# Final RMSNorm tail: an earlier first mean square, and output scaling re-split between the vector and scalar engines

A Trainium2 kernel in raw Bass, reviewed for correctness before it was run.

## The reference

~~~python
import jax
import jax.numpy as jnp
from jax import lax
import numpy as np
D_MODEL = 1024
BATCH = 1
SEQ = 256
DEPTH = 2
HEAD_DIM = 64
ROPE_THETA = 10000.0
NORM_EPS = 1e-6
Q_BLOCK = 128
D_FF = 2816
A_HEADS = 4
IDX_HEADS = 4
IDX_DIM = 64
DSA_TOPK_MAX = 256
B_HEADS = 4
MOBA_BLOCK = 256
MOBA_TOPK = 3
C_HEADS = 8
C_GROUPS = 2
C_REP = C_HEADS // C_GROUPS
CMP_BLOCK = 32
CMP_STRIDE = 16
CMP_HIDDEN = 128
SLC_BLOCK = 64
SLC_TOPN = 16
WINDOW = 512
FORCE_SCORE = 1e30
N_BRANCH = 3
A_WIDTH = A_HEADS * HEAD_DIM
B_WIDTH = B_HEADS * HEAD_DIM
C_WIDTH = C_HEADS * HEAD_DIM
IN_SIZES = (A_WIDTH, 2 * HEAD_DIM, IDX_HEADS * IDX_DIM, IDX_DIM, IDX_HEADS, 3 * B_WIDTH, C_WIDTH, 6 * C_GROUPS * HEAD_DIM, 3 * C_HEADS, N_BRANCH * D_MODEL)
IN_COLS = sum(IN_SIZES)
kernel_name = 'hybrid_dsa_moba_nsa_macaron'
def _rmsnorm(x, g):
    xf = x.astype(jnp.float32)
    y = xf * lax.rsqrt(jnp.mean(xf * xf, axis=-1, keepdims=True) + NORM_EPS)
    return (y * g.astype(jnp.float32)).astype(x.dtype)
def _swiglu(x, w_gate, w_up, w_down):
    return (jax.nn.silu(x @ w_gate) * (x @ w_up)) @ w_down
def _rope(x, pos):
    half = x.shape[-1] // 2
    inv = ROPE_THETA ** (-jnp.arange(half, dtype=jnp.float32) / half)
    ang = pos.astype(jnp.float32)[:, None] * inv[None, :]
    cos = jnp.cos(ang)[:, None, :]
    sin = jnp.sin(ang)[:, None, :]
    xf = x.astype(jnp.float32)
    x1, x2 = xf[..., :half], xf[..., half:]
    return jnp.concatenate([x1 * cos - x2 * sin, x1 * sin + x2 * cos], axis=-1).astype(x.dtype)
def _masked_softmax(s, mask):
    s = jnp.where(mask, s.astype(jnp.float32), -jnp.inf)
    m = jnp.max(s, axis=-1, keepdims=True)
    m = jnp.where(jnp.isfinite(m), m, 0.0)
    p = jnp.exp(s - m)
    den = jnp.sum(p, axis=-1, keepdims=True)
    return p / jnp.where(den > 0, den, 1.0)
def _qslice(a, q0):
    return lax.dynamic_slice_in_dim(a, q0, Q_BLOCK, axis=1)
def _sweep(fn, T):
    out = lax.map(fn, jnp.arange(T // Q_BLOCK))
    nC, B, Qb, H, dh = out.shape
    return jnp.transpose(out, (1, 0, 2, 3, 4)).reshape(B, nC * Qb, H * dh)
def _dsa_attention(q, k, v, iq, ik, iw):
    T = q.shape[1]
    topk = min(DSA_TOPK_MAX, T // 4)
    kpos = jnp.arange(T)
    idx_scale = (IDX_HEADS * IDX_DIM) ** -0.5
    scale = HEAD_DIM ** -0.5
    gather = jax.vmap(lambda a, i: a[i])
    def block(c):
        q0 = c * Q_BLOCK
        tq = q0 + jnp.arange(Q_BLOCK)
        logits = jnp.einsum('bqhe,bse->bqhs', _qslice(iq, q0), ik)
        score = jnp.einsum('bqh,bqhs->bqs', _qslice(iw, q0).astype(jnp.float32), jax.nn.relu(logits).astype(jnp.float32)) * idx_scale
        score = jnp.where(kpos[None, None, :] <= tq[None, :, None], score, -jnp.inf)
        _, sel = lax.top_k(score, topk)
        k_sel = gather(k, sel)
        v_sel = gather(v, sel)
        s = jnp.einsum('bqhd,bqkd->bqhk', _qslice(q, q0), k_sel) * scale
        p = _masked_softmax(s, (sel <= tq[None, :, None])[:, :, None, :])
        return jnp.einsum('bqhk,bqkd->bqhd', p.astype(v.dtype), v_sel)
    return _sweep(block, T)
def _moba_attention(q, k, v):
    B, T, H, dh = q.shape
    scale = dh ** -0.5
    nb = max(-(-T // MOBA_BLOCK), MOBA_TOPK + 1)
    pad = ((0, 0), (0, nb * MOBA_BLOCK - T), (0, 0), (0, 0))
    kp = jnp.pad(k, pad)
    vp = jnp.pad(v, pad)
    kb = kp.reshape(B, nb, MOBA_BLOCK, H, dh)
    kmean = jnp.mean(kb.astype(jnp.float32), axis=2)
    kbh = jnp.transpose(kb, (0, 3, 1, 2, 4))
    vbh = jnp.transpose(vp.reshape(B, nb, MOBA_BLOCK, H, dh), (0, 3, 1, 2, 4))
    bi = jnp.arange(B)[:, None, None, None]
    hi = jnp.arange(H)[None, None, :, None]
    blk = jnp.arange(nb)
    def block(c):
        q0 = c * Q_BLOCK
        tq = q0 + jnp.arange(Q_BLOCK)
        own = q0 // MOBA_BLOCK
        qc = _qslice(q, q0)
        gate = jnp.einsum('bqhd,bnhd->bqhn', qc.astype(jnp.float32), kmean)
        gate = jnp.where(blk < own, gate, -jnp.inf)
        _, sel = lax.top_k(gate, MOBA_TOPK)
        k_sel = kbh[bi, hi, sel]
        v_sel = vbh[bi, hi, sel].reshape(B, Q_BLOCK, H, MOBA_TOPK * MOBA_BLOCK, dh)
        s_sel = jnp.einsum('bqhd,bqhjsd->bqhjs', qc, k_sel).reshape(B, Q_BLOCK, H, MOBA_TOPK * MOBA_BLOCK)
        m_sel = jnp.repeat(sel < own, MOBA_BLOCK, axis=-1)
        k_own = lax.dynamic_slice_in_dim(kp, own * MOBA_BLOCK, MOBA_BLOCK, axis=1)
        v_own = lax.dynamic_slice_in_dim(vp, own * MOBA_BLOCK, MOBA_BLOCK, axis=1)
        s_own = jnp.einsum('bqhd,bshd->bqhs', qc, k_own)
        m_own = (own * MOBA_BLOCK + jnp.arange(MOBA_BLOCK))[None, :] <= tq[:, None]
        s = jnp.concatenate([s_sel, s_own], axis=-1) * scale
        mask = jnp.concatenate([m_sel, jnp.broadcast_to(m_own[None, :, None, :], (B, Q_BLOCK, H, MOBA_BLOCK))], axis=-1)
        p = _masked_softmax(s, mask).astype(v.dtype)
        n_sel_keys = MOBA_TOPK * MOBA_BLOCK
        return (jnp.einsum('bqhm,bqhmd->bqhd', p[..., :n_sel_keys], v_sel)
                + jnp.einsum('bqhs,bshd->bqhd', p[..., n_sel_keys:], v_own))
    return _sweep(block, T)
def _compress(kv, pos_emb, w1, w2):
    B, T, G, dh = kv.shape
    nc = (T - CMP_BLOCK) // CMP_STRIDE + 1
    idx = jnp.arange(nc)[:, None] * CMP_STRIDE + jnp.arange(CMP_BLOCK)[None, :]
    blk = kv[:, idx] + pos_emb[:, None, :]
    flat = jnp.transpose(blk, (0, 1, 3, 2, 4)).reshape(B, nc, G, CMP_BLOCK * dh)
    return jax.nn.gelu(flat @ w1) @ w2
def _nsa_attention(q_raw, q_rot, k_cmp, v_cmp, k_slc, v_slc, k_win, v_win, gates):
    B, T = q_raw.shape[0], q_raw.shape[1]
    G, R, dh = C_GROUPS, C_REP, HEAD_DIM
    scale = dh ** -0.5
    nc = k_cmp.shape[1]
    ns = T // SLC_BLOCK
    n_sel = min(SLC_TOPN, ns)
    cmp_start = jnp.arange(nc) * CMP_STRIDE
    cmp_last = cmp_start + CMP_BLOCK - 1
    slc_start = jnp.arange(ns) * SLC_BLOCK
    overlap = ((cmp_start[:, None] < slc_start[None, :] + SLC_BLOCK) & (slc_start[None, :] <= cmp_last[:, None])).astype(jnp.float32)
    blk = jnp.arange(ns)
    k_sb = jnp.transpose(k_slc.reshape(B, ns, SLC_BLOCK, G, dh), (0, 3, 1, 2, 4))
    v_sb = jnp.transpose(v_slc.reshape(B, ns, SLC_BLOCK, G, dh), (0, 3, 1, 2, 4))
    wpad = ((0, 0), (WINDOW, 0), (0, 0), (0, 0))
    k_wp = jnp.pad(k_win, wpad)
    v_wp = jnp.pad(v_win, wpad)
    win_off = jnp.arange(WINDOW + Q_BLOCK) - WINDOW
    bi = jnp.arange(B)[:, None, None, None]
    gi = jnp.arange(G)[None, None, :, None]
    def block(c):
        q0 = c * Q_BLOCK
        tq = q0 + jnp.arange(Q_BLOCK)
        qn = _qslice(q_raw, q0).reshape(B, Q_BLOCK, G, R, dh)
        qr = _qslice(q_rot, q0).reshape(B, Q_BLOCK, G, R, dh)
        s_c = jnp.einsum('bqgrd,bngd->bqgrn', qn, k_cmp) * scale
        p_c = _masked_softmax(s_c, (cmp_last[None, :] <= tq[:, None])[None, :, None, None, :])
        o_c = jnp.einsum('bqgrn,bngd->bqgrd', p_c.astype(v_cmp.dtype), v_cmp)
        imp = jnp.einsum('bqgrn,nj->bqgj', p_c, overlap)
        jq = tq // SLC_BLOCK
        adm = blk[None, :] <= jq[:, None]
        forced = (blk[None, :] == 0) | (blk[None, :] == jq[:, None]) | (blk[None, :] == jq[:, None] - 1)
        score = jnp.where(adm[None, :, None, :], imp, -jnp.inf)
        score = jnp.where((adm & forced)[None, :, None, :], FORCE_SCORE, score)
        _, sel = lax.top_k(score, n_sel)
        k_sel = k_sb[bi, gi, sel]
        v_sel = v_sb[bi, gi, sel].reshape(B, Q_BLOCK, G, n_sel * SLC_BLOCK, dh)
        s_s = jnp.einsum('bqgrd,bqgjsd->bqgrjs', qr, k_sel).reshape(B, Q_BLOCK, G, R, n_sel * SLC_BLOCK) * scale
        kpos = (sel[..., None] * SLC_BLOCK + jnp.arange(SLC_BLOCK)).reshape(B, Q_BLOCK, G, n_sel * SLC_BLOCK)
        p_s = _masked_softmax(s_s, (kpos <= tq[None, :, None, None])[:, :, :, None, :])
        o_s = jnp.einsum('bqgrm,bqgmd->bqgrd', p_s.astype(v_slc.dtype), v_sel)
        k_wc = lax.dynamic_slice_in_dim(k_wp, q0, WINDOW + Q_BLOCK, axis=1)
        v_wc = lax.dynamic_slice_in_dim(v_wp, q0, WINDOW + Q_BLOCK, axis=1)
        kpos_w = q0 + win_off
        diff = tq[:, None] - kpos_w[None, :]
        mask_w = (diff >= 0) & (diff < WINDOW) & (kpos_w[None, :] >= 0)
        s_w = jnp.einsum('bqgrd,bkgd->bqgrk', qr, k_wc) * scale
        p_w = _masked_softmax(s_w, mask_w[None, :, None, None, :])
        o_w = jnp.einsum('bqgrk,bkgd->bqgrd', p_w.astype(v_win.dtype), v_wc)
        g = _qslice(gates, q0).reshape(B, Q_BLOCK, G, R, 3)
        o = g[..., 0:1] * o_c + g[..., 1:2] * o_s + g[..., 2:3] * o_w
        return o.reshape(B, Q_BLOCK, C_HEADS, dh)
    return _sweep(block, T)
def setup_inputs(seed: int = 0) -> dict:
    key = jax.random.key(seed)
    k = jax.random.split(key, 22)
    L, D = DEPTH, D_MODEL
    def nrm(kk, shape, fan_in):
        return jax.random.normal(kk, shape, jnp.float32) * (fan_in ** -0.5)
    def gain(kk, shape):
        return 1.0 + 0.05 * jax.random.normal(kk, shape, jnp.float32)
    cmp_in = CMP_BLOCK * HEAD_DIM
    return {
        'x': jax.random.normal(k[0], (BATCH, SEQ, D), jnp.float32),
        'ffn1_norm': gain(k[1], (L, D)),
        'ffn1_w_gate': nrm(k[2], (L, D, D_FF), D),
        'ffn1_w_up': nrm(k[3], (L, D, D_FF), D),
        'ffn1_w_down': nrm(k[4], (L, D_FF, D), D_FF),
        'mix_norm': gain(k[5], (L, D)),
        'w_in': nrm(k[6], (L, D, IN_COLS), D),
        'cmp_pos_k': 0.1 * jax.random.normal(k[7], (L, CMP_BLOCK, HEAD_DIM), jnp.float32),
        'cmp_w1_k': nrm(k[8], (L, cmp_in, CMP_HIDDEN), cmp_in),
        'cmp_w2_k': nrm(k[9], (L, CMP_HIDDEN, HEAD_DIM), CMP_HIDDEN),
        'cmp_pos_v': 0.1 * jax.random.normal(k[10], (L, CMP_BLOCK, HEAD_DIM), jnp.float32),
        'cmp_w1_v': nrm(k[11], (L, cmp_in, CMP_HIDDEN), cmp_in),
        'cmp_w2_v': nrm(k[12], (L, CMP_HIDDEN, HEAD_DIM), CMP_HIDDEN),
        'w_branch_a': nrm(k[13], (L, A_WIDTH, D), A_WIDTH),
        'w_branch_b': nrm(k[14], (L, B_WIDTH, D), B_WIDTH),
        'w_branch_c': nrm(k[15], (L, C_WIDTH, D), C_WIDTH),
        'w_out': nrm(k[16], (L, D, D), D),
        'ffn2_norm': gain(k[17], (L, D)),
        'ffn2_w_gate': nrm(k[18], (L, D, D_FF), D),
        'ffn2_w_up': nrm(k[19], (L, D, D_FF), D),
        'ffn2_w_down': nrm(k[20], (L, D_FF, D), D_FF),
        'final_norm': gain(k[21], (D,)),
    }
def reference(x, ffn1_norm, ffn1_w_gate, ffn1_w_up, ffn1_w_down, mix_norm, w_in,
              cmp_pos_k, cmp_w1_k, cmp_w2_k, cmp_pos_v, cmp_w1_v, cmp_w2_v,
              w_branch_a, w_branch_b, w_branch_c, w_out,
              ffn2_norm, ffn2_w_gate, ffn2_w_up, ffn2_w_down, final_norm):
    B, T, D = x.shape
    pos = jnp.arange(T)
    cuts = np.cumsum(IN_SIZES)[:-1].tolist()
    for l in range(DEPTH):
        x = x + 0.5 * _swiglu(_rmsnorm(x, ffn1_norm[l]), ffn1_w_gate[l], ffn1_w_up[l], ffn1_w_down[l])
        h = _rmsnorm(x, mix_norm[l])
        a_q, a_kv, i_q, i_k, i_w, b_qkv, c_q, c_kv, c_g, m_g = jnp.split(h @ w_in[l], cuts, axis=-1)
        a_q = _rope(a_q.reshape(B, T, A_HEADS, HEAD_DIM), pos)
        a_k = _rope(a_kv[..., None, :HEAD_DIM], pos)[:, :, 0]
        a_v = a_kv[..., HEAD_DIM:]
        i_q = _rope(i_q.reshape(B, T, IDX_HEADS, IDX_DIM), pos)
        i_k = _rope(i_k[:, :, None, :], pos)[:, :, 0]
        y_a = _dsa_attention(a_q, a_k, a_v, i_q, i_k, i_w) @ w_branch_a[l]
        b_qkv = b_qkv.reshape(B, T, 3, B_HEADS, HEAD_DIM)
        y_b = _moba_attention(_rope(b_qkv[:, :, 0], pos), _rope(b_qkv[:, :, 1], pos), b_qkv[:, :, 2]) @ w_branch_b[l]
        c_q = c_q.reshape(B, T, C_HEADS, HEAD_DIM)
        c_kv = c_kv.reshape(B, T, 6, C_GROUPS, HEAD_DIM)
        k_cmp = _compress(c_kv[:, :, 0], cmp_pos_k[l], cmp_w1_k[l], cmp_w2_k[l])
        v_cmp = _compress(c_kv[:, :, 1], cmp_pos_v[l], cmp_w1_v[l], cmp_w2_v[l])
        c_gates = jax.nn.sigmoid(c_g.reshape(B, T, C_HEADS, 3))
        y_c = _nsa_attention(c_q, _rope(c_q, pos), k_cmp, v_cmp,
                             _rope(c_kv[:, :, 2], pos), c_kv[:, :, 3],
                             _rope(c_kv[:, :, 4], pos), c_kv[:, :, 5], c_gates) @ w_branch_c[l]
        g = jax.nn.sigmoid(m_g.reshape(B, T, N_BRANCH, D))
        x = x + (g[:, :, 0] * y_a + g[:, :, 1] * y_b + g[:, :, 2] * y_c) @ w_out[l]
        x = x + 0.5 * _swiglu(_rmsnorm(x, ffn2_norm[l]), ffn2_w_gate[l], ffn2_w_up[l], ffn2_w_down[l])
    return _rmsnorm(x, final_norm)
_drawn_inputs = setup_inputs
def setup_inputs(seed=0):
    import zlib
    import numpy as np
    out = dict(_drawn_inputs(seed))
    spreads = {}
    factors = {'cmp_pos_k': 8.0}
    for name, (base, spread) in spreads.items():
        noise = np.random.default_rng([zlib.crc32(name.encode()), seed]).standard_normal(out[name].shape)
        drawn = base * np.exp(spread * noise) if base else spread * noise
        out[name] = jnp.asarray(drawn.astype(out[name].dtype))
    for name, factor in factors.items():
        out[name] = (out[name] * factor).astype(out[name].dtype)
    return out
~~~

## The kernel before

This version passed the check below.

Parts that the change does not touch are left out, as marked.

~~~python
from contextlib import ExitStack
import numpy as np
import concourse.bass as bass
from concourse import mybir
F32 = mybir.dt.float32
F32R = mybir.dt.float32r
BF16 = mybir.dt.bfloat16
ALU = mybir.AluOpType
ACT = mybir.ActivationFunctionType
AX_X = mybir.AxisListType.X
ds = bass.ds
P = 128
SEQ, D, DFF, DEPTH = 256, 1024, 2816, 2
NT = SEQ // P
KD = D // P
HD = 64
EPS = 1e-6
ATT_SCALE = HD ** -0.5
IDX_SCALE = (4 * HD) ** -0.5
TOPK = SEQ // 4
NCMP, CMP_STRIDE, CMP_BLOCK = 15, 16, 32
CPAD = 16
BIG = 1e30
FILL = -3.0e38
TAKEN = -3.4e38
A_Q, A_K, A_V, I_Q, I_K, I_W = 0, 256, 320, 384, 640, 704
B_Q, B_K, B_V, C_Q = 708, 964, 1220, 1476
C_KC, C_VC, C_KS, C_VS, C_KW, C_VW, C_G, M_G = 1988, 2116, 2244, 2372, 2500, 2628, 2756, 2780
NPROJ = M_G
LASTU = NPROJ - 5 * 512
SLAB = 2048
FSTEP = 256
NSTEP = DFF // FSTEP
FFN_SLABS = 3 * NSTEP
MIX_SLABS = 33
LAYER_SLABS = 2 * FFN_SLABS + MIX_SLABS
M_LAST = ((10, 0, 3), (11, 3, 3), (12, 6, 2))
M_BR, M_WO = 25, 29
QBLK = {"A": 0, "I": 2, "B": 4, "R": 6}
KBLK = {"A": 0, "I": 1, "B": 2, "S": 4, "W": 6}
NQB, NKB, NRB = 10, 8, 18
ROPE = {
# ... lines 43 to 49 left out
FILLS = [((0, 1), ("qs", 0), ("qs", 1)), ((2, 3), ("k", 0), ("q", 2)), ((4, 5), ("q", 3), ("k", 1)),
# ... lines 51 to 53 left out
NFILL = len(FILLS) + 2
T1 = 5
SCORE_ORDER = [(1, 0), (0, 1), (3, 0), (2, 1), (1, 1), (0, 0), (3, 1), (2, 0)]
PAIRS = ["I", "C", "B", "S0", "W0", "S1", "W1", "A"]
ENDS = ["B", "W0", "W1", "A"]
SLOTS = [0, 1, 2, 3, 4, 5, 6, None, 7, None]
def pair_at(e):
    return SLOTS[e] if 0 <= e < len(SLOTS) else None
LAST_ORDER = [0, 2, 1, 3]
V_STEPS = 220
SETUP_WARM, SETUP_G = 1, 18
def build(nc, x_in, ffn1_w_gate, ffn1_w_up, ffn1_w_down, w_in, cmp_w1_k, cmp_w2_k, cmp_w1_v, cmp_w2_v,
# ... lines 66 to 68 left out
    with ctx:
        def sb(name, shape, dt=F32):
            return ctx.enter_context(nc.sbuf_tensor(name, shape, dt))
        def sem(name):
            return ctx.enter_context(nc.semaphore(name))
# ... lines 74 to 106 left out
        rtmp = prob[:, 0, 0:NT * 8 * HD].rearrange("p (t h c) -> p t h c", t=NT, h=8)
        xg = gr[:, D:3 * D].rearrange("p (m c) -> p m c", m=4)
        last_ms = sb("last_ms", [P, 2 * NT])
        warm = sb("warm", [P, 1])
# ... lines 111 to 123 left out
        mhalf = sb("mhalf", [P, NT])
        rstd = sb("rstd", [P, NT])
        hrstd = sb("hrstd", [P, NT])
        work = sb("work", [P, 384])
# ... lines 128 to 140 left out
        ps = ctx.enter_context(nc.psum_tensor("ps", [P, 8, 512], F32))
# ... lines 142 to 199 left out
        out_done = sem("out_done")
        last_rstd = sem("last_rstd")
        xg_done = sem("xg_done")
        scaled_out = [sem(f"scaled_out{m}") for m in range(4)]
        at_step = {}
        def ends(l, f):
# ... lines 206 to 237 left out
        def heads_of(pair):
            if pair == "A":
                return QBLK["A"], KBLK["A"], 0, lambda h: A_V, A_Q
            if pair == "I":
                return QBLK["I"], KBLK["I"], 0, None, None
            if pair == "B":
                return QBLK["B"], KBLK["B"], 1, lambda h: B_V + h * HD, B_Q
# ... lines 245 to 247 left out
        PT_FILLS = [(0, 0), (1, 0), (1, 1)]
# ... lines 249 to 252 left out
        PT_LAYER = fills_before(len(PAIRS))
        HID_T, K_OUT, V_OUT = slice(256, 320), slice(320, 352), slice(352, 416)
# ... lines 255 to 267 left out
        PT_ACT = 1 + 2 * (len(PAIRS) - 2)
# ... lines 269 to 299 left out
        TABLE_DMAS = 5
        def out_part(m):
            half, t = LAST_ORDER[m] // 2, LAST_ORDER[m] % 2
            return out[0, t * P:(t + 1) * P, half * 512:half * 512 + 512]
        block = ctx.enter_context(nc.Block())
        @block.vector
        def _(dve):
            count = [0]
            def step(ins, name=None):
                count[0] += 1
                ins.then_inc(v_step, 1)
                if name is not None:
                    at_step[name] = count[0]
            def own(l):
# ... lines 314 to 322 left out
            def prep(l, n, banks, blocks=range(4)):
                for k in [2 * b + j for b in blocks for j in range(2)]:
# ... lines 325 to 327 left out
                    nc.vector.scalar_tensor_tensor(ht_lo[:, k, :], src, gain(l, n, k),
                                                   ht_hi[:, k, :].bitcast(F32), ALU.mult,
                                                   ALU.subtract).then_inc(htl, 1)
            def residual(l, n, bank0, factor, last_slab, banks=None):
                for g in range(4):
                    if g == 2 and banks:
# ... lines 334 to 345 left out
            def products(l, f, i):
                r = l * 2 + f
                for t in range(NT):
# ... lines 349 to 351 left out
                    bank = t + (first_bank(f) if isinstance(i, int) and i == 0 else 0)
                    nc.vector.scalar_tensor_tensor(act[:, t, :], ps[:, bank, FSTEP:2 * FSTEP], rstd[:, t:t + 1],
                                                   sg[:, t, :], ALU.mult, ALU.mult).then_inc(act_done, 1)
            def act_rest(l, f, i):
# ... lines 356 to 410 left out
            def fill_out(l, f):
                dve.wait_ge(fill_ps, l * NFILL + f + 1)
                copy_fill(lambda o, i, k: step(nc.vector.tensor_scalar(o, i, k, None, ALU.mult)), f)
                at_step["fill", f] = count[0]
            def cmp_windows(l):
# ... lines 416 to 428 left out
            def hidden(l):
# ... lines 430 to 439 left out
                own(l)
                step(nc.vector.tensor_scalar(hid[:, 0:32], hid2[:, 0:32], 0.5, None, ALU.mult))
                for g in range(2):
                    hv = hid2[:, 32 + g * CPAD:32 + (g + 1) * CPAD].unsqueeze(1).broadcast_to([P, 4, CPAD])
                    step(nc.vector.tensor_scalar(hid_v[:, 4 * g:4 * g + 4, :], hv, 0.5, None, ALU.mult),
                         ("hidden",))
            def compressed_out(l):
# ... lines 447 to 468 left out
            def scaled(l, e, t):
# ... lines 470 to 487 left out
                for h in range(4):
                    pv = prob_view(b, t)[:, h, :]
                    rd = rden[:, b, 4 * t + h:4 * t + h + 1]
                    if pair in "AB":
                        ins = nc.vector.tensor_scalar(pv, pv, rd, None, ALU.mult)
                    else:
                        g, br = int(pair[1]), 1 if pair[0] == "S" else 2
# ... lines 495 to 544 left out
            def mixer(l):
                S = FFN_SLABS
# ... lines 547 to 574 left out
                for e in range(len(SLOTS)):
                    k, before = pair_at(e), pair_at(e - 1)
                    if e > 0 and k is not None:
                        maxima(l, k)
                    if before is not None and before >= 2:
                        dve.wait_ge(pt_ps, l * PT_LAYER + fills_before(before) + 2)
                        dve.wait_ge(o_ps, l * 6 + products_to(before - 1))
# ... lines 582 to 586 left out
                    if e == 1:
                        index_scores(l, 1)
                    if e > 0 and k is not None:
                        scaled(l, k, 0)
                    if k == len(PAIRS) - 1:
                        scaled(l, k, 1)
                    if e > 0:
                        convert(l, S + 17 + e)
                    if k is not None and 1 < k < len(PAIRS) - 1:
                        scaled(l, k, 1)
                    for _ in range(rounds[e]):
                        select_round(l, done)
                        done += 1
                assert done == 8
                heads_rest(l, 2)
                heads_rest(l, 3)
                convert(l, S + 27)
                branch_out(l, 1, 0)
                convert(l, S + 28)
                branch_out(l, 2, 1, range(0, 2))
                convert(l, S + 29)
                branch_out(l, 2, 1, range(2, 4))
                branch_out(l, 0, 2, range(0, 3))
                turned_rest(l, 0)
                turned_rest(l, 1)
                branch_out(l, 0, 2, range(3, 4))
                convert(l, S + 30)
                for n in range(2, 4):
                    turned_rest(l, n)
                for m in range(31, 34):
                    convert(l, S + m)
                residual(l, 1, 0, 1.0, S + 32, (4, 5))
            def mean_square(t):
                dve.wait_ge(ssq_done, 3 * DEPTH * NT + 2 * t + 2)
                nc.vector.scalar_tensor_tensor(msq[:, t:t + 1], last_ms[:, 2 * t:2 * t + 1], EPS,
                                               last_ms[:, 2 * t + 1:2 * t + 2], ALU.add, ALU.add)\
                    .then_inc(last_rstd, 1)
            dve.sem_inc(lo_done, 3)
            dve.wait_ge(setup_pe, 1)
            nc.vector.tensor_copy(cols[:, :], ps[:, 0, 0:112]).then_inc(setup_v, 1)
            dve.wait_ge(setup_g, SETUP_G)
            convert(0, 0)
            for l in range(DEPTH):
                count[0] = 0
                ffn(l, 0)
                mixer(l)
                ffn(l, 1)
                assert count[0] == V_STEPS, count[0]
            gf = gr[:, 0:D]
            dve.wait_ge(setup_w, 16)
            n_last = ((DEPTH - 1) * 3 + 2) * 3
            for m, g in enumerate(LAST_ORDER):
                half, t = g // 2, g % 2
                c = slice(half * 512, half * 512 + 512)
                xv = x[:, t, c]
                if m < 3:
                    dve.wait_ge(sub_out, n_last + m + 1)
                else:
                    wait_used(dve, DEPTH - 1, LAYER_SLABS - 1)
                nc.vector.scalar_tensor_tensor(xv, ps[:, 4 + g, :], 0.5, xv, ALU.mult, ALU.add).then_inc(x_new, 1)
                if m < 3:
                    dve.wait_ge(x_new, 3 * DEPTH * 4 + m + 1)
                    nc.vector.tensor_tensor(xg[:, m, :], xv, gf[:, c], ALU.mult).then_inc(xg_done, 1)
                if m == 2:
                    mean_square(0)
                    for h in range(2):
                        dve.wait_ge(last_rstd, 2)
                        nc.vector.tensor_scalar(xg[:, h, :], xg[:, h, :], rstd[:, 0:1], None, ALU.mult)\
                            .then_inc(scaled_out[h], 1)
            mean_square(1)
            dve.wait_ge(last_rstd, 4)
            nc.vector.scalar_tensor_tensor(xg[:, 3, :], x[:, 1, 512:D], rstd[:, 1:2], gf[:, 512:D], ALU.mult,
                                           ALU.mult).then_inc(scaled_out[3], 1)
        @block.gpsimd
        def _(pool):
            n = [0]
            def step(ins):
                n[0] += 1
                ins.then_inc(setup_g, 1)
            def own():
                pool.wait_ge(setup_g, n[0])
            step(nc.gpsimd.memset(mhalf[:, :], -0.5))
            assert n[0] == SETUP_WARM
            step(nc.gpsimd.memset(ident[:, :], 0.0))
            step(nc.gpsimd.memset(ident_b[:, :], 0.0))
            own()
            for m in (ident, ident_b):
                step(nc.gpsimd.affine_select(out=m[:, :], in_=m[:, :], compare_op=ALU.not_equal, fill=1.0, base=0,
                                             pattern=[[-1, P]], channel_multiplier=1))
            step(nc.gpsimd.memset(cmask[:, :, :], 0.0))
            step(nc.gpsimd.memset(cmask_b[:, :, :], 0.0))
            step(nc.gpsimd.memset(kmask_b[:, :, :], 0.0))
            step(nc.gpsimd.memset(valid[:, :], 1.0))
            step(nc.gpsimd.memset(hsel[:, :], 1.0))
            step(nc.gpsimd.memset(kc_t[:, :, :, :], 0.0))
            own()
            for m, fill in ((cmask, FILL), (cmask_b, -BIG)):
                step(nc.gpsimd.affine_select(out=m[:, :, :], in_=m[:, :, :], compare_op=ALU.is_ge, fill=fill, base=0,
                                             pattern=[[P, NT], [-1, SEQ]], channel_multiplier=1))
            step(nc.gpsimd.affine_select(out=kmask_b[:, :, :], in_=kmask_b[:, :, :], compare_op=ALU.is_ge, fill=-BIG,
                                         base=1 - CMP_BLOCK, pattern=[[P, NT], [-CMP_STRIDE, CPAD]],
                                         channel_multiplier=1))
            step(nc.gpsimd.affine_select(out=valid[:, :], in_=valid[:, :], compare_op=ALU.is_ge, fill=0.0,
                                         base=1 - CMP_BLOCK, pattern=[[P, NT]], channel_multiplier=1))
            step(nc.gpsimd.affine_select(out=hsel[:, :], in_=hsel[:, :], compare_op=ALU.is_ge, fill=0.0,
                                         base=0, pattern=[[-CPAD, 8]], channel_multiplier=1))
            own()
            step(nc.gpsimd.affine_select(out=hsel[:, :], in_=hsel[:, :], compare_op=ALU.is_ge, fill=0.0,
                                         base=CPAD - 1, pattern=[[CPAD, 8]], channel_multiplier=-1))
            step(nc.gpsimd.tensor_tensor(fold[:, :], ident[:, 0:64], ident[:, 64:P], ALU.add))
            assert n[0] == SETUP_G, n[0]
            pool.wait_ge(x_loaded, 16)
            pool.sem_inc(x_new, 4)
            def norm(p):
                pool.wait_ge(ssq_done, p * NT + NT)
                apart(pool)
                nc.gpsimd.tensor_scalar(msq[:, :], ssq[:, :], 1.0 / D, EPS, ALU.mult, ALU.add).then_inc(rstd_ready, 1)
                pool.wait_ge(rstd_ready, p * 3 + 1)
                nc.gpsimd.tensor_tensor(rstd[:, :], msq[:, :], mhalf[:, :], ALU.pow).then_inc(rstd_ready, 1)
                pool.wait_ge(rstd_ready, p * 3 + 2)
                apart(pool)
                nc.gpsimd.tensor_scalar(hrstd[:, :], rstd[:, :], 0.5, None, ALU.mult).then_inc(rstd_ready, 1)
            for l in range(DEPTH):
                norm(l * 3)
                norm(l * 3 + 1)
                for w in range(6):
                    for t in range(NT):
                        pool.wait_ge(gate_t, l * 12 + 2 * w + t + 1)
                        apart(pool)
                        gv = gate[:, t, w // 2, (w % 2) * 512:(w % 2 + 1) * 512]
                        nc.gpsimd.tensor_scalar(gv, gv, 0.5, 0.5, ALU.mult, ALU.add).then_inc(gate_ready, 1)
# ... lines 718 to 723 left out
            for t in range(NT):
                pool.wait_ge(last_rstd, 2 * t + 1)
                nc.gpsimd.tensor_tensor(rstd[:, t:t + 1], msq[:, t:t + 1], mhalf[:, t:t + 1], ALU.pow)\
                    .then_inc(last_rstd, 1)
        @block.scalar
        def _(eng):
# ... lines 730 to 734 left out
            def convert(l, s, w=SLAB):
# ... lines 736 to 738 left out
                n = slot(s)
                nc.scalar.activation(whi[:, n, 0:w], raw[:, n, 0:w], ACT.Copy).then_inc(hi_done, 1)
            def squares(p):
                for t in range(NT):
                    nc.scalar.activation(p_t[:, t, :].bitcast(BF16), x[:, t, :], ACT.Square,
                                         accum_out=ssq[:, t:t + 1]).then_inc(ssq_done, 1)
            def prep(l, n, banks, blocks=range(4)):
                for k in [2 * b + j for b in blocks for j in range(2)]:
                    eng.wait_ge(xt_ps, (l * 3 + n) * 4 + k // 2 + 1)
                    src = ps[:, banks[(k // 2) % 2], (k % 2) * SEQ:(k % 2 + 1) * SEQ]
                    nc.scalar.activation(ht_hi[:, k, :], src, ACT.Copy,
                                         scale=gain(l, n, k)).then_inc(hth, 1)
                if 3 in blocks:
                    squares(l * 3 + n)
            def silu(l, f, i, first):
                r, s0 = l * 2 + f, f * (FFN_SLABS + MIX_SLABS)
                wait_used(eng, l, s0 + 1 if first else s0 + 3 * i if isinstance(i, int) else (i, s0))
                for t in range(NT):
                    if not first:
                        eng.wait_ge(act_done, r * (2 * NSTEP) + i * 2 + t - 1)
                    nc.scalar.activation(sg[:, t, :], ps[:, t + (first_bank(f) if first else 0), 0:FSTEP], ACT.Silu,
                                         scale=rstd[:, t:t + 1]).then_inc(silu_done, 1)
            def act_round(l, f, i):
                eng.wait_ge(at_ps, (l * 2 + f) * NSTEP + i + 1)
                nc.scalar.activation(act_parts(i)[0], ps[:, 2, :], ACT.Copy).then_inc(ath, 1)
            def ffn(l, f):
                n, s0 = 2 * f, f * (FFN_SLABS + MIX_SLABS)
# ... lines 766 to 792 left out
            def project_out(l, u):
                w = 512 if u < 5 else LASTU
                wait_used(eng, l, FFN_SLABS + (2 * u + 1 if u < 5 else 12))
                for t in range(NT):
                    nc.scalar.activation(pr[:, t, u * 512:u * 512 + w], ps[:, 2 * (u % 2) + t, 0:w], ACT.Copy,
                                         scale=rstd[:, t:t + 1]).then_inc(proj_done, 1)
            def gates(l, w):
                wait_used(eng, l, FFN_SLABS + 14 + 2 * w)
                for t in range(NT):
                    nc.scalar.activation(gate[:, t, w // 2, (w % 2) * 512:(w % 2 + 1) * 512], ps[:, t, :], ACT.Tanh,
                                         scale=hrstd[:, t:t + 1]).then_inc(gate_t, 1)
            def exps(l, e, before=None):
                pair, b = PAIRS[e], e % 2
                if pair == "I":
                    eng.wait_ge(sc_ps, l * len(PAIRS) + e + 1)
                    for t in range(NT):
                        o = prob_view(b, t).rearrange("p (j e) c -> p j e c", e=2)
                        ins = nc.scalar.activation(o, score_views(t), ACT.Relu, scale=IDX_SCALE)
                    ins.then_inc(exp_done, 1)
                    return
# ... lines 813 to 819 left out
                for t in range(NT):
                    if t == 1:
                        wait_step(eng, l, ("max", e, 1))
                        if before is not None and before >= 2:
                            prob_out(l, before, 2)
                    for h in range(4):
# ... lines 826 to 829 left out
            def prob_out(l, e, f):
                eng.wait_ge(pt_ps, l * PT_LAYER + fills_before(e) + f + 1)
                if PAIRS[e] == "C":
                    nc.scalar.activation(pc_t, ps[:, pt_bank(e, f), 0:SEQ], ACT.Copy).then_inc(pt_a, 1)
                    return
                if e > 2:
                    eng.wait_ge(o_ps, l * 6 + products_to(e - 1))
                nc.scalar.activation(p_t[:, f, :], ps[:, pt_bank(e, f), :], ACT.Copy).then_inc(pt_a, 1)
            def heads_out(l, n):
                eng.wait_ge(o_ps, l * 6 + products_to(PAIRS.index(ENDS[n])))
# ... lines 840 to 842 left out
                nc.scalar.activation(hi[:, :, :].rearrange("p j c -> p (j c)"), ps[:, heads_bank(n), :],
                                     ACT.Copy).then_inc(heads_hi, 1)
            def turned(l, n):
                k, bank = 2 * n, 4 + n
                eng.wait_ge(ot_ps, l * 4 + n + 1)
                nc.scalar.activation(ht_hi[:, k:k + 2, :].rearrange("p k c -> p (k c)"), ps[:, bank, :],
                                     ACT.Copy).then_inc(ot_h, 1)
            def mixer(l):
                S = FFN_SLABS
# ... lines 852 to 860 left out
                for f in range(0, NFILL, 2):
                    if f == T1 + 1:
                        convert(l, S + 14)
                        eng.wait_ge(proj_done, l * 12 + 12)
                        nc.scalar.activation(cgt[:, :, :], pr[:, :, C_G:C_G + 24], ACT.Tanh,
                                             scale=0.5).then_inc(cg_done, 1)
                    eng.wait_ge(fill_ps, l * NFILL + f + 1)
                    copy_fill(lambda o, i, k: copied.append(nc.scalar.activation(o, i, ACT.Copy, scale=k)), f)
                    copied.pop().then_inc(fill_a, 1)
                    copied.clear()
                convert(l, S + 15)
                convert(l, S + 16)
                gates(l, 0)
                exps(l, 0)
                wait_step(eng, l, ("gelu arg",))
                nc.scalar.activation(hid3[:, :], hid2[:, :], ACT.Tanh, scale=0.7978845608028654).then_inc(gelu_t, 1)
                convert(l, S + 17)
                for e in range(len(SLOTS)):
                    k, before = pair_at(e), pair_at(e - 1)
                    if e in (2, 4, 6, 8):
                        gates(l, e // 2)
                    if before:
                        prob_out(l, before, 0)
                    if e == 4:
                        heads_out(l, 0)
                    if e == 6:
                        heads_out(l, 1)
                    if e > 0:
                        convert(l, S + 17 + e)
                    if k:
                        exps(l, k, before)
                    elif before:
                        prob_out(l, before, 2)
                gates(l, 5)
                heads_out(l, 2)
                heads_out(l, 3)
                for m in range(27, 30):
                    convert(l, S + m)
                for n in range(2):
                    turned(l, n)
                convert(l, S + 30)
                for n in range(2, 4):
                    turned(l, n)
                for m in range(31, 35):
                    convert(l, S + m)
            def warm_up():
                nc.scalar.activation(warm[:, :], mhalf[:, 0:1], ACT.Silu).then_inc(warmed, 1)
            copied = []
            eng.wait_ge(setup_g, SETUP_WARM)
            warm_up()
            convert(0, 0)
            for dst, src in tables[1:]:
                eng.dma_start(dst, src).then_inc(tables_in, 16)
            for l in range(DEPTH):
                ffn(l, 0)
                mixer(l)
                ffn(l, 1)
            for m, g in enumerate(LAST_ORDER):
                half, t = g // 2, g % 2
                eng.wait_ge(x_new, 3 * DEPTH * 4 + m + 1)
                nc.scalar.activation(p_t[:, t, half * 256:(half + 1) * 256].bitcast(BF16),
                                     x[:, t, half * 512:(half + 1) * 512], ACT.Square, scale=D ** -0.5,
                                     accum_out=last_ms[:, m:m + 1]).then_inc(ssq_done, 1)
            eng.wait_ge(last_rstd, 4)
            eng.wait_ge(xg_done, 3)
            nc.scalar.activation(xg[:, 2, :], xg[:, 2, :], ACT.Copy, scale=rstd[:, 1:2]).then_inc(scaled_out[2], 1)
            eng.wait_ge(scaled_out[2], 1)
            eng.dma_start(out_part(2), xg[:, 2, :]).then_inc(out_done, 16)
        @block.tensor
        def _(pe):
            def three(o, xh, xl, wh, wl, start, stop):
                nc.tensor.matmul(o, xh, wh, start=start, stop=False)
                nc.tensor.matmul(o, xh, wl, start=False, stop=False)
                return nc.tensor.matmul(o, xl, wh, start=False, stop=stop)
            def ready(l, s):
                wait_hi(pe, l, s)
                wait_lo(pe, l, s)
            def prep(l, n, banks, blocks=range(4)):
                for b in blocks:
                    pe.wait_ge(x_new, (l * 3 + n) * 4 + 2 * (b // 2) + 2)
                    if b >= 2:
                        pe.wait_ge(htl, (l * 3 + n) * KD + 2 * (b - 1))
                    for j in range(2):
                        for t in range(NT):
                            ins = nc.tensor.transpose(ps[:, banks[b % 2], j * SEQ + t * P:j * SEQ + (t + 1) * P],
                                                      x[:, t, (2 * b + j) * P:(2 * b + j + 1) * P], ident[:, :])
                    ins.then_inc(xt_ps, 1)
            def wide(l, s, k0, nk, banks, width, kstart, kstop, first=False, n=0, halfway=None, at=2):
                ready(l, s)
                wv = whi[:, slot(s), 0:nk * width].rearrange("p (k c) -> p k c", k=nk)
                wr = wlo[:, slot(s), 0:nk * width].rearrange("p (k c) -> p k c", k=nk)
                for kk in range(nk):
                    k = k0 + kk
                    if halfway and kk == at:
                        halfway()
                    if first:
                        pe.wait_ge(htl, (l * 3 + n) * KD + k + 1)
                    for t in range(NT):
                        ins = three(ps[:, banks[t], 0:width], ht_hi[:, k, t * P:(t + 1) * P],
                                    ht_lo[:, k, t * P:(t + 1) * P], wv[:, kk, :], wr[:, kk, :],
                                    k == kstart, k == kstop)
                ins.then_inc(slab_used, 1)
            def tall(l, s, hi, lo, k0, bank0, start, stop, signal=None, between={}, bank_of=lambda g: g,
                     order=range(4)):
                ready(l, s)
                wv = whi[:, slot(s), :].rearrange("p (j c) -> p j c", j=2)
                wr = wlo[:, slot(s), :].rearrange("p (j c) -> p j c", j=2)
                for g in order:
                    half, t = g // 2, g % 2
                    if g in between:
                        between[g]()
                    for j in range(2):
                        ins = three(ps[:, bank0 + bank_of(g), :], hi[:, k0 + j, t * P:(t + 1) * P],
                                    lo[:, k0 + j, t * P:(t + 1) * P], wv[:, j, half * 512:(half + 1) * 512],
                                    wr[:, j, half * 512:(half + 1) * 512], start and j == 0, stop and j == 1)
                    if g == 3:
                        ins.then_inc(slab_used, 1)
                    elif signal is not None:
                        ins.then_inc(signal, 1)
            def gate_up(l, f, i, first=False, halfway=None):
                r, s0 = l * 2 + f, f * (FFN_SLABS + MIX_SLABS)
                if not first:
                    pe.wait_ge(act_done, r * (2 * NSTEP) + i * 2)
                for a in range(2):
                    s = s0 + a if first else s0 + 3 * i - 1 + a if isinstance(i, int) else (i, s0 - 1 + a)
                    b = first_bank(f) if first else 0
                    wide(l, s, 4 * a, 4, (b, b + 1), 512, 0, KD - 1, first, 2 * f,
                         halfway if a == 0 else None)
            def turn(l, f, i):
                r = l * 2 + f
# ... lines 991 to 996 left out
            def down(l, f, i, s, start=False, between={}, order=range(4)):
# ... lines 998 to 1000 left out
                else:
                    tall(l, s, at_hi, at_lo, 0, 4, start, False, None, between)
            def ffn(l, f):
                s0, last = f * (FFN_SLABS + MIX_SLABS), NSTEP - 1
# ... lines 1005 to 1023 left out
                else:
                    down(l, f, last, s0 + FFN_SLABS - 1, order=LAST_ORDER)
            def fill(l, f):
                bank = 4 + f % 4
# ... lines 1028 to 1152 left out
            def mixer(l):
                S = FFN_SLABS
                for u in range(5):
# ... lines 1156 to 1158 left out
                    for a in range(2):
                        wide(l, S + 2 * u + a, 4 * a, 4, banks, 512, 0, KD - 1, u == 0, 1,
                             (lambda: prep(l, 1, (2, 3), [2, 3])) if u == a == 0 else None)
                pe.wait_ge(proj_done, l * 12 + 8)
                for m, k0, nk in M_LAST:
# ... lines 1164 to 1188 left out
                for e in range(len(SLOTS)):
# ... lines 1190 to 1192 left out
                    if before:
                        turn_probs(l, before, 0)
                    if k is not None:
                        scores(l, k)
                    if before and before >= 2:
# ... lines 1198 to 1203 left out
                    wide(l, S + 15 + e, 4 * (e % 2), 4, (0, 1), 512, 0, KD - 1,
                         halfway=compressed if e == 0 else None, at=3)
                    if before and before >= 2:
                        weighted(l, before)
# ... lines 1208 to 1215 left out
                for a in range(4):
# ... lines 1217 to 1219 left out
                    if a == 0:
                        tall(l, S + 29, ht_hi, ht_lo, 0, 0, True, False, None,
                             {3: lambda: wait_step(pe, l, ("gated", 0, 3))})
                    elif a < 3:
# ... lines 1224 to 1236 left out
        @block.sync
        def _(sp):
            def load(l, s, parts):
                i, c = of(s)
                before = c - 3
                sp.wait_ge(lo_done, l * LAYER_SLABS + i * 3 + before + 1 + 3)
                for dst, src in parts:
                    sp.dma_start(dst, src).then_inc(raw_in[slot(s)], 16)
            def rows_cols(w, l, r0, nk, c0, n):
                v = w[ds(l, 1), ds(r0, nk * P), ds(c0, n)]
                return v.rearrange("a (k p) c -> p (a k) c", p=P)
            def slab(s, nk):
                return lambda w: raw[:, slot(s), 0:nk * w].rearrange("p (k c) -> p k c", k=nk)
            def load_gate_up(l, s, wg, wu, a, col):
                v = slab(s, 4)(512)
                load(l, s, [(v[:, :, 0:FSTEP], rows_cols(wg, l, 512 * a, 4, col, FSTEP)),
                            (v[:, :, FSTEP:], rows_cols(wu, l, 512 * a, 4, col, FSTEP))])
            def load_halves(l, s, w, r0, nk, c0, n):
                v = slab(s, nk)(n)
                h = nk // 2
                load(l, s, [(v[:, 0:h, :], rows_cols(w, l, r0, h, c0, n)),
                            (v[:, h:nk, :], rows_cols(w, l, r0 + h * P, nk - h, c0, n))])
            def ffn(l, f, wg, wu, wd):
                s0 = f * (FFN_SLABS + MIX_SLABS)
                for a in range(2):
                    load_gate_up(l, s0 + a, wg, wu, a, 0)
                with sp.Fori(1, NSTEP) as i:
                    for a in range(2):
                        load_gate_up(l, (i, s0 - 1 + a), wg, wu, a, i * FSTEP)
                    load_halves(l, (i, s0 + 1), wd, i * FSTEP - FSTEP, 2, 0, D)
                load_halves(l, s0 + FFN_SLABS - 1, wd, DFF - FSTEP, 2, 0, D)
                if ends(l, f):
                    sp.wait_ge(x_new, (l * 3 + 2) * 4 + 4)
                    sp.dma_start(gr[:, 0:D], final_norm.rearrange("(a d) -> a d", a=1).broadcast_to([P, D]))\
                        .then_inc(setup_w, 16)
            def mixer(l):
                S = FFN_SLABS
                for m in range(10):
                    load_halves(l, S + m, w_in, 512 * (m % 2), 4, 512 * (m // 2), 512)
                sp.wait_ge(ssq_done, (l * 3 + 1) * NT + NT)
                sp.wait_ge(slab_used, l * LAYER_SLABS + FFN_SLABS + 3)
                for v, a, w in ((0, 0, cmp_w1_k), (1, 0, cmp_w1_v), (1, 1, cmp_w1_v)):
                    sp.dma_start(w1[v][a], rows_cols(w, l, 8 * a * P, 8, 0, P)).then_inc(w1_in[v], 16)
                for m, k0, nk in M_LAST:
                    load_halves(l, S + m, w_in, k0 * P, nk, 5 * 512, LASTU)
                for m in (13, 14):
                    load_halves(l, S + m, w_in, 512 * (m - 13), 4, M_G, 512)
                for q in range(2, 12):
                    if q == 5:
                        sp.wait_ge(fill_ps, (l + 1) * NFILL)
                        sp.dma_start(w1[0][1], rows_cols(cmp_w1_k, l, 8 * P, 8, 0, P)).then_inc(w1_in[0], 16)
                    load_halves(l, S + 13 + q, w_in, 512 * (q % 2), 4, M_G + 512 * (q // 2), 512)
                for m, w, r0 in ((25, w_branch_b, 0), (26, w_branch_c, 0), (27, w_branch_c, 256),
                                 (28, w_branch_a, 0), (29, w_out, 0), (30, w_out, 256), (31, w_out, 512),
                                 (32, w_out, 768)):
                    load_halves(l, S + m, w, r0, 2, 0, D)
            for l in range(DEPTH):
                ffn(l, 0, ffn1_w_gate, ffn1_w_up, ffn1_w_down)
                mixer(l)
                ffn(l, 1, ffn2_w_gate, ffn2_w_up, ffn2_w_down)
            for m in (0, 1, 3):
                sp.wait_ge(scaled_out[m], 1)
                sp.dma_start(out_part(m), xg[:, m, :]).then_inc(out_done, 16)
            sp.wait_ge(out_done, 4 * 16)
_INS = ["x", "ffn1_w_gate", "ffn1_w_up", "ffn1_w_down", "w_in", "cmp_w1_k", "cmp_w2_k", "cmp_w1_v", "cmp_w2_v",
        "w_branch_a", "w_branch_b", "w_branch_c", "w_out", "ffn2_w_gate", "ffn2_w_up", "ffn2_w_down", "final_norm"]
_ROWS = ["ffn1_norm", "mix_norm", "ffn2_norm", "cmp_pos_k", "cmp_pos_v"]
def rope_tables():
    half = HD // 2
    inv = np.float32(10000.0) ** (-np.arange(half, dtype=np.float32) / np.float32(half))
    ang = np.arange(SEQ, dtype=np.float32)[:, None] * inv[None, :].astype(np.float32)
    c, s = np.cos(ang).astype(np.float32), np.sin(ang).astype(np.float32)
    return np.concatenate([c, c], 1), np.concatenate([-s, s], 1)
def kernel(**inputs):
    import concourse.bacc as _bacc
    from concourse.bass_utils import run_bass_kernel_spmd as _run
    nc = _bacc.Bacc("TRN2", target_bir_lowering=False, num_devices=1)
    arrays, args = {}, []
    given = [(name, np.ascontiguousarray(inputs[name])) for name in _INS]
    given.append(("rows", np.concatenate([np.asarray(inputs[name]).reshape(-1, P) for name in _ROWS])))
    given += list(zip(("cos_t", "sin_t"), rope_tables()))
    for name, a in given:
        arrays[f"in_{name}_dram"] = a
        args.append(nc.dram_tensor(f"in_{name}_dram", a.shape, mybir.dt.from_np(a.dtype), kind="ExternalInput").ap())
    args.append(nc.dram_tensor("out_0_dram", (1, SEQ, D), F32, kind="ExternalOutput").ap())
    build(nc, *args)
    r = _run(nc, [arrays], core_ids=[0])
    return r.results[0]["out_0_dram"]
~~~

## The change

The tail of the kernel applies the final norm to four half-row output parts and stores them. The change forms the mean square of row tile 0 as soon as both of its halves exist (after part 1), so GpSimd can compute that reciprocal root while the vector engine goes on with parts 2 and 3. Scaling of part 1 moves to the scalar engine beside part 2. The vector engine keeps parts 0 and 3 and no longer stalls mid-loop for `rstd`, and the sync queue stores part 1 first.

~~~diff
--- before.py
+++ after.py
@@ -646,15 +646,13 @@
                 nc.vector.scalar_tensor_tensor(xv, ps[:, 4 + g, :], 0.5, xv, ALU.mult, ALU.add).then_inc(x_new, 1)
                 if m < 3:
                     dve.wait_ge(x_new, 3 * DEPTH * 4 + m + 1)
                     nc.vector.tensor_tensor(xg[:, m, :], xv, gf[:, c], ALU.mult).then_inc(xg_done, 1)
-                if m == 2:
+                if m == 1:
                     mean_square(0)
-                    for h in range(2):
-                        dve.wait_ge(last_rstd, 2)
-                        nc.vector.tensor_scalar(xg[:, h, :], xg[:, h, :], rstd[:, 0:1], None, ALU.mult)\
-                            .then_inc(scaled_out[h], 1)
             mean_square(1)
+            dve.wait_ge(last_rstd, 2)
+            nc.vector.tensor_scalar(xg[:, 0, :], xg[:, 0, :], rstd[:, 0:1], None, ALU.mult).then_inc(scaled_out[0], 1)
             dve.wait_ge(last_rstd, 4)
             nc.vector.scalar_tensor_tensor(xg[:, 3, :], x[:, 1, 512:D], rstd[:, 1:2], gf[:, 512:D], ALU.mult,
                                            ALU.mult).then_inc(scaled_out[3], 1)
         @block.gpsimd
@@ -920,11 +918,14 @@
                 eng.wait_ge(x_new, 3 * DEPTH * 4 + m + 1)
                 nc.scalar.activation(p_t[:, t, half * 256:(half + 1) * 256].bitcast(BF16),
                                      x[:, t, half * 512:(half + 1) * 512], ACT.Square, scale=D ** -0.5,
                                      accum_out=last_ms[:, m:m + 1]).then_inc(ssq_done, 1)
-            eng.wait_ge(last_rstd, 4)
-            eng.wait_ge(xg_done, 3)
-            nc.scalar.activation(xg[:, 2, :], xg[:, 2, :], ACT.Copy, scale=rstd[:, 1:2]).then_inc(scaled_out[2], 1)
+            for m in (1, 2):
+                t = LAST_ORDER[m] % 2
+                eng.wait_ge(last_rstd, 2 * t + 2)
+                eng.wait_ge(xg_done, m + 1)
+                nc.scalar.activation(xg[:, m, :], xg[:, m, :], ACT.Copy, scale=rstd[:, t:t + 1])\
+                    .then_inc(scaled_out[m], 1)
             eng.wait_ge(scaled_out[2], 1)
             eng.dma_start(out_part(2), xg[:, 2, :]).then_inc(out_done, 16)
         @block.tensor
         def _(pe):
@@ -1293,9 +1294,9 @@
             for l in range(DEPTH):
                 ffn(l, 0, ffn1_w_gate, ffn1_w_up, ffn1_w_down)
                 mixer(l)
                 ffn(l, 1, ffn2_w_gate, ffn2_w_up, ffn2_w_down)
-            for m in (0, 1, 3):
+            for m in (1, 0, 3):
                 sp.wait_ge(scaled_out[m], 1)
                 sp.dma_start(out_part(m), xg[:, m, :]).then_inc(out_done, 16)
             sp.wait_ge(out_done, 4 * 16)
 _INS = ["x", "ffn1_w_gate", "ffn1_w_up", "ffn1_w_down", "w_in", "cmp_w1_k", "cmp_w2_k", "cmp_w1_v", "cmp_w2_v",
~~~

## The check

The check is the build for the chip, then a run in the instruction-level simulator with its race detector on. The run must end, and the outputs must be finite and agree with the reference within bounds. The ways it can end:

A. it passes
B. a data race: two accesses to the same memory (SBUF, PSUM or DRAM) that nothing orders, a PSUM bank conflict among them
C. a semaphore race: a wait that different increments can meet, or an increment or clear that is not ordered with a wait and can change what the wait sees
D. deadlock or hang: instructions wait on each other for ever, whether the build finds the cycle, the simulator stops, or the run times out
E. NaN or inf turns up in an output or on the way
F. wrong values: finite, but they differ from the reference by more than the check allows
G. a read of memory that was never written or still holds another tile's data, or an access out of bounds
H. the build refuses the kernel: no space, an operand or instruction that the hardware rules do not allow, or a check of the builder such as low-precision accumulation
I. the chip stops the program with an error

## The review, before the run

`LAST_ORDER = [0, 2, 1, 3]` makes parts 0 and 1 the two halves of t=0, and parts 2 and 3 the halves of t=1. Only the tail changes.

**Checked and found safe**
- Mean-square inputs: `squares` raises `ssq_done` to 12, and the tail adds one per part. `mean_square(0)` waits for 14, so `last_ms` columns 0 and 1 are written. `mean_square(1)` waits for 16. ScalarE is the only incrementer.
- Progress: at m == 1 DVE waits for squares 0 and 1, which need `x_new` base+1 and base+2. DVE has already issued both. The later waits form no cycle.
- `xg[:, 1, :]` and `xg[:, 2, :]`: DVE writes them and ScalarE rescales them in place after `eng.wait_ge(xg_done, m + 1)`. `xg_done` has one incrementer, in order.
- Stores: `scaled_out[m]` still gets exactly one increment per part, 1 and 2 from ScalarE and 0 and 3 from DVE. Each DMA waits on its own semaphore. `out_done` reaches 64 from four DMAs, and only the full count is waited on.
- `msq` and `rstd`: the two row tiles use disjoint columns. Old readers of `rstd` (silu, products) precede the squares or the DVE tail, so the Pool overwrite is ordered after them.
- Shapes, dtypes and arithmetic are unchanged. The scalar Copy with a per-partition scale was already used for part 2.

**Least trusted: `last_rstd`**

Two engines increment this semaphore:
- D0: DVE, `mean_square(0)`.
- P0: Pool, `pow` for t=0, after `pool.wait_ge(last_rstd, 1)`.
- D1: DVE, `mean_square(1)`.
- P1: Pool, `pow` for t=1, after `wait_ge(last_rstd, 3)`.

The waits assume the order D0, P0, D1, P1, so that 2 means "rstd[:, 0:1] is ready".

In the old code DVE ran `dve.wait_ge(last_rstd, 2)` inside the `if m == 2` block, before `mean_square(1)`. At that point only D0 and P0 could have happened, so D1 always followed P0. That wait did two jobs: it protected the scaling and it kept the count in order.

The new code moves the wait after `mean_square(1)`. The search for another path from P0 to D1 goes as follows:
- Between D0 and D1, DVE waits on `sub_out`, `x_new`, `wait_used` and `ssq_done`.
- Those come from PE, DVE itself and ScalarE's squares.
- The squares wait only on `x_new`.
- None depends on Pool's `pow`, so P0 and D1 are unordered.

The count can therefore reach 2 as D0+P0 or as D0+D1. Two waits are exposed:
- DVE: `dve.wait_ge(last_rstd, 2)` comes directly after D1. DVE's own two increments satisfy it with P0 still pending. The following `tensor_scalar` then reads `rstd[:, 0:1]` with nothing ordering it after Pool's write.
- ScalarE: `eng.wait_ge(last_rstd, 2 * t + 2)` with t=0 is the same wait for 2. D1 may land before or after it. Part 1 could be scaled by the previous norm's `rstd`.

The waits for 3 and 4 are sound. Three needs D0, D1 and P0, and four needs all of them. Pool's wait for 1 needs only D0, since D1 follows D0.

In simulated time P0 probably lands early, because a one-column `pow` competes with two more output parts. The numbers would likely be right and the run would likely end. The protocol still leaves the wait for 2 ambiguous, and a race detector is built to report that. The unordered `rstd[:, 0:1]` read is the data-race face of the same defect, but the semaphore ambiguity is the root and is likely to be named first. One semaphore per row tile, or a DVE wait for 2 before `mean_square(1)`, would close it.

Chances: A 8%, B 8%, C 80%, D 1%, E 0.5%, F 1%, G 0.5%, H 0.5%, I 0.5%.

Forecast: C

## The result

The version failed with a semaphore race.

~~~text
SemaphoreRace: DVE (I-1708) increments semaphore 152:last_rstd from 2 to 3 and is not ordered after Activation (I-2873)'s wait for it >= 2, which can be met by Pool (I-1885) (incremented it to 2) and also by this update: on hardware the wait may pass after either.
~~~

## The repair

A later version passed the same check. Against the failing version:

~~~diff
--- before.py
+++ after.py
@@ -192,18 +192,19 @@
         pt_ps = sem("pt_ps")
         pt_a = sem("pt_a")
         o_ps = sem("o_ps")
         heads_hi = sem("heads_hi")
         ot_ps = sem("ot_ps")
         ot_h = sem("ot_h")
         y_ps = sem("y_ps")
         zsum = sem("zsum")
         out_done = sem("out_done")
+        last_msq = sem("last_msq")
         last_rstd = sem("last_rstd")
         xg_done = sem("xg_done")
         scaled_out = [sem(f"scaled_out{m}") for m in range(4)]
         at_step = {}
         def ends(l, f):
             return l == DEPTH - 1 and f == 1
         def first_bank(f):
             return 6 if f else 4
         def of(s):
@@ -614,19 +615,19 @@
                 for n in range(2, 4):
                     turned_rest(l, n)
                 for m in range(31, 34):
                     convert(l, S + m)
                 residual(l, 1, 0, 1.0, S + 32, (4, 5))
             def mean_square(t):
                 dve.wait_ge(ssq_done, 3 * DEPTH * NT + 2 * t + 2)
                 nc.vector.scalar_tensor_tensor(msq[:, t:t + 1], last_ms[:, 2 * t:2 * t + 1], EPS,
                                                last_ms[:, 2 * t + 1:2 * t + 2], ALU.add, ALU.add)\
-                    .then_inc(last_rstd, 1)
+                    .then_inc(last_msq, 1)
             dve.sem_inc(lo_done, 3)
             dve.wait_ge(setup_pe, 1)
             nc.vector.tensor_copy(cols[:, :], ps[:, 0, 0:112]).then_inc(setup_v, 1)
             dve.wait_ge(setup_g, SETUP_G)
             convert(0, 0)
             for l in range(DEPTH):
                 count[0] = 0
                 ffn(l, 0)
                 mixer(l)
@@ -644,21 +645,21 @@
                 else:
                     wait_used(dve, DEPTH - 1, LAYER_SLABS - 1)
                 nc.vector.scalar_tensor_tensor(xv, ps[:, 4 + g, :], 0.5, xv, ALU.mult, ALU.add).then_inc(x_new, 1)
                 if m < 3:
                     dve.wait_ge(x_new, 3 * DEPTH * 4 + m + 1)
                     nc.vector.tensor_tensor(xg[:, m, :], xv, gf[:, c], ALU.mult).then_inc(xg_done, 1)
                 if m == 1:
                     mean_square(0)
             mean_square(1)
+            dve.wait_ge(last_rstd, 1)
+            nc.vector.tensor_scalar(xg[:, 0, :], xg[:, 0, :], rstd[:, 0:1], None, ALU.mult).then_inc(scaled_out[0], 1)
             dve.wait_ge(last_rstd, 2)
-            nc.vector.tensor_scalar(xg[:, 0, :], xg[:, 0, :], rstd[:, 0:1], None, ALU.mult).then_inc(scaled_out[0], 1)
-            dve.wait_ge(last_rstd, 4)
             nc.vector.scalar_tensor_tensor(xg[:, 3, :], x[:, 1, 512:D], rstd[:, 1:2], gf[:, 512:D], ALU.mult,
                                            ALU.mult).then_inc(scaled_out[3], 1)
         @block.gpsimd
         def _(pool):
             n = [0]
             def step(ins):
                 n[0] += 1
                 ins.then_inc(setup_g, 1)
             def own():
@@ -714,19 +715,19 @@
                         gv = gate[:, t, w // 2, (w % 2) * 512:(w % 2 + 1) * 512]
                         nc.gpsimd.tensor_scalar(gv, gv, 0.5, 0.5, ALU.mult, ALU.add).then_inc(gate_ready, 1)
                 for g in range(4):
                     half, t = g // 2, g % 2
                     wait_step(pool, l, ("gated", 2, g))
                     a, b = (gate[:, t, br, half * 512:(half + 1) * 512] for br in (1, 2))
                     nc.gpsimd.tensor_tensor(a, a, b, ALU.add).then_inc(zsum, 1)
                 norm(l * 3 + 2)
             for t in range(NT):
-                pool.wait_ge(last_rstd, 2 * t + 1)
+                pool.wait_ge(last_msq, t + 1)
                 nc.gpsimd.tensor_tensor(rstd[:, t:t + 1], msq[:, t:t + 1], mhalf[:, t:t + 1], ALU.pow)\
                     .then_inc(last_rstd, 1)
         @block.scalar
         def _(eng):
             tables = list(table_loads())
             eng.dma_start(rows[:, :], rows_dram).then_inc(rows_in, 16)
             for dst, src in tables[0:1]:
                 eng.dma_start(dst, src).then_inc(tables_in, 16)
             eng.dma_start(x[:, :, :], x_in.rearrange("a (t p) d -> p (a t) d", p=P)).then_inc(x_loaded, 16)
@@ -915,19 +916,19 @@
                 ffn(l, 1)
             for m, g in enumerate(LAST_ORDER):
                 half, t = g // 2, g % 2
                 eng.wait_ge(x_new, 3 * DEPTH * 4 + m + 1)
                 nc.scalar.activation(p_t[:, t, half * 256:(half + 1) * 256].bitcast(BF16),
                                      x[:, t, half * 512:(half + 1) * 512], ACT.Square, scale=D ** -0.5,
                                      accum_out=last_ms[:, m:m + 1]).then_inc(ssq_done, 1)
             for m in (1, 2):
                 t = LAST_ORDER[m] % 2
-                eng.wait_ge(last_rstd, 2 * t + 2)
+                eng.wait_ge(last_rstd, t + 1)
                 eng.wait_ge(xg_done, m + 1)
                 nc.scalar.activation(xg[:, m, :], xg[:, m, :], ACT.Copy, scale=rstd[:, t:t + 1])\
                     .then_inc(scaled_out[m], 1)
             eng.wait_ge(scaled_out[2], 1)
             eng.dma_start(out_part(2), xg[:, 2, :]).then_inc(out_done, 16)
         @block.tensor
         def _(pe):
             def three(o, xh, xl, wh, wl, start, stop):
                 nc.tensor.matmul(o, xh, wh, start=start, stop=False)
~~~

## Which parts matter

Each of these was run through the same check:

- only the part of the repair at lines 924 to 924 (from `eng.wait_ge(last_rstd, 2 * t + 2)`) of the failing version: failed with a data race ("RaceCondition: Single-core race (core 0) / READ(rstd) without proper synchronization with prior op WRITE(rstd) which is Pool instruction #74, but this READ is only synchronized with Pool instructions through #73. / Prior Instruction I-1885 :  PL TensorTensor wait:S[last_rstd]>=1 out=[dt.float32@rstd_set:[[2, 128], [1, 1]]] in=[dt.float32@msq_set:[[2, 128], [1, 1]], dt.float32@mhalf_set:[[2, 128], [1, 1]]] op=AluOpType.pow  update:S[last_rstd]++1")
- the repair without its part at lines 623 to 623 (from `.then_inc(last_rstd, 1)`) of the failing version: deadlocked ("DeadlockException: Deadlock detected! / simulate(): machine quiescent with 7 timeline(s) still parked — deadlock: /   core 0 I-1885: parked on SemWait { wait: SyncWait { sync_type: semaphore, id: 152, ant_name: Some("last_msq"), wait_mode: sem_ge_imm, wait_value: Some(1), wait_reg: None }, receive_overhead_ns: 35 }")
- the repair without its part at lines 653 to 655 (from `dve.wait_ge(last_rstd, 2)`) of the failing version: deadlocked ("DeadlockException: Deadlock detected! / simulate(): machine quiescent with 6 timeline(s) still parked — deadlock: /   core 0 I-1712: parked on SemWait { wait: SyncWait { sync_type: semaphore, id: 153, ant_name: Some("last_rstd"), wait_mode: sem_ge_imm, wait_value: Some(4), wait_reg: None }, receive_overhead_ns: 7 }")
- the repair without its part at lines 723 to 723 (from `pool.wait_ge(last_rstd, 2 * t + 1)`) of the failing version: deadlocked ("DeadlockException: Deadlock detected! / simulate(): machine quiescent with 9 timeline(s) still parked — deadlock: /   core 0 I-1710: parked on SemWait { wait: SyncWait { sync_type: semaphore, id: 153, ant_name: Some("last_rstd"), wait_mode: sem_ge_imm, wait_value: Some(1), wait_reg: None }, receive_overhead_ns: 7 }")
- the repair without its part at lines 924 to 924 (from `eng.wait_ge(last_rstd, 2 * t + 2)`) of the failing version: deadlocked ("DeadlockException: Deadlock detected! / simulate(): machine quiescent with 5 timeline(s) still parked — deadlock: /   core 0 I-2876: parked on SemWait { wait: SyncWait { sync_type: semaphore, id: 153, ant_name: Some("last_rstd"), wait_mode: sem_ge_imm, wait_value: Some(4), wait_reg: None }, receive_overhead_ns: 4 }")
- only the part of the repair at lines 201 to 201 (from `last_rstd = sem("last_rstd")`) of the failing version: failed with a semaphore race, as before

## Why

**The fault.** Two engines count on `last_rstd`. DVE adds one per `mean_square(t)`, and Pool adds one per `pow`. With D0 and D1 for DVE's increments and P0 and P1 for Pool's, every wait assumes the order D0, P0, D1, P1, so that 2 means "`rstd[:, 0:1]` is ready".

Pool keeps its side of that order with `pool.wait_ge(last_rstd, 2 * t + 1)`: P0 follows D0, and P1 needs a count of 3. Nothing on Pool's side holds D1 back until P0.

In the old version the hold was on DVE. `dve.wait_ge(last_rstd, 2)` stood inside `if m == 2:`, before `mean_square(1)`, when only D0 and P0 could have counted. The change moves this wait below `mean_square(1)`. Between D0 and D1, DVE now waits only on `sub_out`, `x_new`, `wait_used` and `ssq_done`, and no printed source of these needs P0.

So the count can reach 2 as D0+P0 or as D0+D1. The change also adds a second reader of the value 2: ScalarE's `eng.wait_ge(last_rstd, 2 * t + 2)` for part 1, where t is 0.

**The message.** In the simulated run Pool (I-1885) raised the count to 2 and DVE (I-1708) then raised it from 2 to 3. An increment of DVE's from 2 to 3 is D1, since D0 must come before P0. The tool objects that D1 is not ordered after Activation's wait for `>= 2`, so D1 could have met that wait instead of P0.

**The repair.** It gives each direction its own semaphore. `.then_inc(last_msq, 1)` and `pool.wait_ge(last_msq, t + 1)` carry DVE to Pool. `last_rstd` is then incremented by Pool alone and is waited on for 1 and 2 by DVE and for `t + 1` by ScalarE. A count of 1 can now only mean P0. This is a cure, because the ambiguous value no longer exists.

**What the part runs show.** The parts are one renumbering: the two runs of a single part and the four runs that left one part out all failed:
- The declaration alone fails with the semaphore race as before.
- ScalarE's new wait alone gives a data race on `rstd`. With the old shared count, 1 is reached by D0, before Pool's `pow`.
- Without the change at `.then_inc(last_rstd, 1)`, nothing increments `last_msq`, and Pool's I-1885 parks on it for 1.
- Without Pool's new wait, Pool's first `wait_ge(last_rstd, 1)` stands before the only instructions that increment `last_rstd`, its own. DVE's scaling of part 0, later in DVE's code, waits for the same 1 and is the waiter quoted.
- Without DVE's or ScalarE's new wait values, that engine waits for 4 on a semaphore that now ends at 2.

**Not at fault.** The move of `mean_square(0)` to `m == 1`, ScalarE scaling part 1, and the store order `(1, 0, 3)` all remain in the passing version.

**Not settled.** The message names only ScalarE's wait. DVE's own wait for 2, which D0 and D1 can satisfy by themselves, was not reported before the run stopped. In the data-race run the quoted text does not say which engine did the read. Putting `dve.wait_ge(last_rstd, 2)` back before `mean_square(1)` would order D1 after P0, but that was not run. Whether the checker would then accept ScalarE's wait for 2 is open.

## On a chip

Yes, it could do harm: if D1 lands before Pool's `pow` for row tile 0, both waits for 2 can pass and parts 0 and 1 may be scaled by the `rstd` left from the previous norm, giving finite wrong values. This rests on the code, on the tool's words "on hardware the wait may pass after either", and on the Trainium skill's "Trainium Architecture — The Big Picture", which says engines run in parallel and synchronise only through semaphores. How often the timing would allow it is not shown.

## The review in hindsight

The review named the cause and the right letter. The deciding step was noticing that the old `dve.wait_ge(last_rstd, 2)` "did two jobs: it protected the scaling and it kept the count in order", and then searching DVE's waits between D0 and D1 for another path from Pool. Finding none, it wrote that the count can "reach 2 as D0+P0 or as D0+D1", which is what the tool reported, on the ScalarE wait it had listed.

The proposed fixes went further than the evidence. "One semaphore per row tile, or a DVE wait for 2 before `mean_square(1)`, would close it" was stated as certain, and neither was run. By reading, the first holds: on a semaphore of its own row tile Pool's increment always follows DVE's, so 2 has one meaning. The passing repair split the semaphore by direction (`last_msq`, `last_rstd`), not by row tile, and the tool's complaint is about order against ScalarE's wait, which a DVE-side wait may or may not satisfy in the checker.

## What to carry to other kernels

When a wait is moved or removed on a semaphore that two engines increment, list every way the count can reach each waited value; a wait may have been the only thing that kept the increments in sequence. Two engines passing work back and forth are safer with one semaphore per direction, so that each count has one incrementing engine. Make such a split everywhere at once: increments, waits and wait values left on the old numbering deadlocked in the runs above.
